# A change to a kernel

A Trainium2 kernel in raw Bass. Each change is traced through the code before it is run; then its result is given, and at the end why.

## The inputs

From the reference program:

~~~python
D_MODEL = 1024
BATCH = 1
SEQ = 256
DEPTH = 2
HG_HEADS = 4
HG_W = D_MODEL // 4
HG_DK = HG_W // HG_HEADS
ML_HEADS = 4
ML_W = D_MODEL // 4
ML_DH = ML_W // ML_HEADS
FX_HEADS = 8
FX_W = D_MODEL // 2
FX_DH = FX_W // FX_HEADS
D_MIX = HG_W + ML_W + FX_W
SPLIT_SIZES = (HG_W, HG_W, HG_W, HG_W, ML_W, ML_W, ML_W, ML_HEADS, ML_HEADS, ML_W, FX_W, FX_W, FX_W, FX_HEADS)
D_IN = 4 * HG_W + 4 * ML_W + 2 * ML_HEADS + 3 * FX_W + FX_HEADS
CONV_K = 4
CHUNK = 64
Q_BLOCK = 128
D_FF = ((8 * D_MODEL // 3 + 127) // 128) * 128
N_EXPERTS = 8
TOP_K = 2
D_FF_EXPERT = 7 * D_MODEL // 2
EXPERT_BLOCK = 256
N_DENSE = (DEPTH + 1) // 2
N_MOE = DEPTH // 2
EPS = 1e-6
kernel_name = "hymba_style_hgrn2_mlstm_fox_moe"
_drawn_inputs = setup_inputs
def setup_inputs(seed: int = 0) -> dict:
    key = jax.random.key(seed)
    ks = jax.random.split(key, 24)
    f32 = jnp.float32
    def nrm(k, shape, scale):
        return jax.random.normal(k, shape, f32) * scale
    return {
        "x": nrm(ks[0], (BATCH, SEQ, D_MODEL), 1.0),
        "attn_norm": 1.0 + nrm(ks[1], (DEPTH, D_MODEL), 0.02),
        "w_in": nrm(ks[2], (DEPTH, D_MODEL, D_IN), D_MODEL ** -0.5),
        "hgrn_lb": nrm(ks[3], (DEPTH, HG_W), 0.5),
        "hgrn_norm": 1.0 + nrm(ks[4], (DEPTH, HG_W), 0.02),
        "mlstm_conv": nrm(ks[5], (DEPTH, CONV_K, 2 * ML_W), CONV_K ** -0.5),
        "mlstm_b_i": nrm(ks[6], (DEPTH, ML_HEADS), 0.1),
        "mlstm_b_f": jnp.linspace(3.0, 6.0, ML_HEADS, dtype=f32)[None, :] + nrm(ks[7], (DEPTH, ML_HEADS), 0.1),
        "mlstm_norm": 1.0 + nrm(ks[8], (DEPTH, ML_W), 0.02),
        "fox_b_f": jnp.linspace(1.0, 6.0, FX_HEADS, dtype=f32)[None, :] + nrm(ks[9], (DEPTH, FX_HEADS), 0.1),
        "w_out": nrm(ks[10], (DEPTH, D_MIX, D_MODEL), D_MIX ** -0.5),
        "ffn_norm": 1.0 + nrm(ks[11], (DEPTH, D_MODEL), 0.02),
        "dense_w_gate": nrm(ks[12], (N_DENSE, D_MODEL, D_FF), D_MODEL ** -0.5),
        "dense_w_up": nrm(ks[13], (N_DENSE, D_MODEL, D_FF), D_MODEL ** -0.5),
        "dense_w_down": nrm(ks[14], (N_DENSE, D_FF, D_MODEL), D_FF ** -0.5),
        "router": nrm(ks[15], (N_MOE, D_MODEL, N_EXPERTS), D_MODEL ** -0.5),
        "moe_w_gate": nrm(ks[16], (N_MOE, N_EXPERTS, D_MODEL, D_FF_EXPERT), D_MODEL ** -0.5),
        "moe_w_up": nrm(ks[17], (N_MOE, N_EXPERTS, D_MODEL, D_FF_EXPERT), D_MODEL ** -0.5),
        "moe_w_down": nrm(ks[18], (N_MOE, N_EXPERTS, D_FF_EXPERT, D_MODEL), D_FF_EXPERT ** -0.5),
        "final_norm": 1.0 + nrm(ks[19], (D_MODEL,), 0.02),
    }
def setup_inputs(seed=0):
    import zlib
    import numpy as np
    out = dict(_drawn_inputs(seed))
    spreads = {}
    factors = {'hgrn_norm': 7.991,
     'mlstm_b_i': 64.0,
     'mlstm_norm': 4.786,
     'final_norm': 22.561,
     'ffn_norm': 2.864}
    for name, (base, spread) in spreads.items():
        noise = np.random.default_rng([zlib.crc32(name.encode()), seed]).standard_normal(out[name].shape)
        drawn = base * np.exp(spread * noise) if base else spread * noise
        out[name] = __import__('jax').numpy.asarray(drawn.astype(out[name].dtype))
    for name, factor in factors.items():
        out[name] = (out[name] * factor).astype(out[name].dtype)
    return out
~~~

## The kernel

This version passes the check below. Parts that the changes do not touch are left out, as marked.

~~~python
from contextlib import ExitStack
import concourse.bass as bass
# ... lines 3 to 8 stand in the diff
AX = mybir.AxisListType
EPS = 1e-6
BIG = 1e30
BANK = 512
def kernel_body(nc, x, attn_norm, w_in, hgrn_lb, hgrn_norm, mlstm_conv, mlstm_b_i,
# ... lines 14 to 16 left out
    _, SEQ, D = x.shape
    DEPTH = w_in.shape[0]
    T = SEQ // P
    KD = D // P
    HW = hgrn_norm.shape[1]
    FW = D - 2 * HW
    DH = 64
    NH = HW // DH
# ... lines 25 to 27 left out
    NE = router.shape[2]
# ... lines 29 to 38 left out
    SLABS = [[(HF0, HW), (HQ0, HW)], [(MQ0, 2 * HW)], [(FQ0, FW)], [(FK0, FW)], [(FV0, FW)],
             [(MV0, HW), (MO0, HW)], [(HI0, 2 * HW)]]
    FEATURE_MAJOR = [True, True, True, True, False, False, False]
    NHALF = 2 * len(SLABS)
    STEPS = NHALF - 2
# ... lines 44 to 60 stand in the diff
            return ctx.enter_context(nc.sbuf_tensor(name, shape, dt))
        def sem(name):
            return ctx.enter_context(nc.semaphore(name))
        ps = [ctx.enter_context(nc.psum_tensor(f"bank{i}", [P, BANK], F32)) for i in range(8)]
# ... lines 65 to 72 stand in the diff
        PT = last_slot[:, 3072:4096]
        OM = last_slot[:, 0:1024].rearrange("p (t h d) -> p t h d", t=T, h=2 * NH)
        SQ = last_slot[:, 1024:2048].rearrange("p (t h d) -> p t h d", t=T, h=2 * NH)
# ... lines 76 to 98 stand in the diff
        MM = sb("MM", [P, 2 * P])
        LM = sb("LM", [P, 8, P])
        SEL = sb("SEL", [NH, NH, P])
        mhalf = sb("mhalf", [P, 2 * NH])
        PR = sb("PR", [68, P])
        PC = sb("PC", [P, 68])
# ... lines 105 to 108 left out
        LB = sb("LB", [P, 5, 2])
# ... lines 110 to 120 left out
        PCa = PC[:, 0:16].rearrange("p (l c) -> p l c", l=DEPTH)
        PCf = PC[:, 16:32].rearrange("p (l c) -> p l c", l=DEPTH)
        PCc = PC[:, 32:64].rearrange("p (l j c) -> p l j c", l=DEPTH, j=CK)
# ... lines 124 to 149 stand in the diff
        s_prT = sem("param_rows_turned")
        s_pc = sem("param_cols_ready")
        s_lb = sem("lower_bound_steps")
# ... lines 153 to 157 left out
        s_xt = sem("normalised_turned")
        s_hT = sem("hT_ready")
        s_res = sem("residual_added")
# ... lines 161 to 189 left out
        s_S = sem("attn_scores")
# ... lines 191 to 223 left out
        s_rt = sem("routing_steps")
        s_rx = sem("routing_exp")
        s_rk = sem("routing_ranks")
# ... lines 227 to 243 stand in the diff
        s_gi = sem("mlstm_g_turned")
        s_fr = sem("residual_final")
# ... lines 246 to 251 stand in the diff
        RT_DIFF = RT_CHOSEN + 1
        block = ctx.enter_context(nc.Block())
        @block.sync
        def _(sp):
            sp.dma_start(X[:, :, :], x[0].rearrange("(t p) d -> p t d", p=P)).then_inc(s_x, 16)
            sp.dma_start(PR[0:16, :], attn_norm.rearrange("l (c p) -> (l c) p", p=P)).then_inc(s_par, 16)
            sp.dma_start(PR[16:32, :], ffn_norm.rearrange("l (c p) -> (l c) p", p=P)).then_inc(s_par, 16)
            sp.dma_start(PR[32:64, :], mlstm_conv.rearrange("l j (c p) -> (l j c) p", p=P)).then_inc(s_par, 16)
            sp.dma_start(PR[64:68, :], hgrn_lb.rearrange("l (c p) -> (l c) p", p=P)).then_inc(s_par, 16)
            for l in range(DEPTH):
                for src, c0, n in ((mlstm_b_i, 0, NH), (mlstm_b_f, NH, NH), (fox_b_f, 2 * NH, NFH)):
                    sp.dma_start(GB[:, l, c0:c0 + n], src[l:l + 1, :].to_broadcast([P, n])).then_inc(s_par, 16)
                wi = w_in[l].rearrange("(k p) n -> p k n", p=P)
                sp.dma_start(WG[:, l, :, 0:2 * NH], wi[:, :, MI0:MI0 + 2 * NH]).then_inc(s_par, 16)
                sp.dma_start(WG[:, l, :, 2 * NH:16], wi[:, :, FF0:FF0 + NFH]).then_inc(s_par, 16)
            def slot(s, k, n):
                return ring[:, s * SLOT:s * SLOT + k * n].rearrange("p (k n) -> p k n", k=k)
            released = {}
            def claim(u):
                if u - RING in released:
                    sp.wait_ge(*released[u - RING])
                return u % RING
            def columns(u, w, pieces):
                s, at = claim(u), 0
# ... lines 276 to 285 left out
            for l in range(DEPTH):
                u = unit_base[l]
                for i, pieces in enumerate(SLABS):
                    columns(u + i, w_in[l], pieces)
                    released[u + i] = (s_pp, NHALF * l + 2 * i + 2)
                    if l == 0 and i == 0:
                        for ll in range(DEPTH):
                            sp.dma_start(HNG[:, ll, 0:HW], hgrn_norm[ll:ll + 1, :].to_broadcast([P, HW])).then_inc(s_par, 16)
                            sp.dma_start(HNG[:, ll, HW:], mlstm_norm[ll:ll + 1, :].to_broadcast([P, HW])).then_inc(s_par, 16)
                        sp.dma_start(RW[:, :, :], router[0].rearrange("(k p) e -> p k e", p=P)).then_inc(s_par, 16)
# ... lines 296 to 300 left out
                if l == 0:
                    for c0, n in DCH:
                        columns(u, dense_w_gate[0], [(c0, n)])
                        columns(u + 1, dense_w_up[0], [(c0, n)])
                        rows(u + 2, dense_w_down[0], c0, n)
                        blocks = (c0 + n) // P
# ... lines 307 to 337 stand in the diff
            sp.wait_ge(s_lg, 1)
            sp.dma_start(fgain, final_norm.rearrange("(a d) -> a d", a=1).to_broadcast([P, D])).then_inc(s_fg, 16)
            for t in range(T):
                sp.wait_ge(s_fin, t + 1)
                sp.dma_start(out[0, t * P:(t + 1) * P, :], XN[:, t, :]).then_inc(s_out, 16)
            sp.wait_ge(s_out, 16 * T)
        @block.gpsimd
        def _(pool):
# ... lines 346 to 350 left out
            def select(ap, op, pattern, base, mult, fill):
                pool.wait_ge(s_cst, n[0])
                done(pool.affine_select(out=ap, in_=ap, compare_op=op, fill=fill, base=base,
                                        pattern=pattern, channel_multiplier=mult))
# ... lines 355 to 390 left out
            for l in range(DEPTH):
# ... lines 392 to 395 left out
                for k in range(1, LEVELS):
# ... lines 397 to 402 left out
                    pool.tensor_tensor(KDk[:, k % 2, :], HK[:, :], DX[:, k % 2, :], ALU.mult).then_inc(s_kd, 1)
                pool.wait_ge(s_gr, l + 1)
                pool.tensor_scalar(G2[:, :, NH:, :], G2[:, :, NH:, :], 0.5, 0.5, ALU.mult, ALU.add).then_inc(s_g2, 1)
                pool.wait_ge(s_g2, 2 * l + 1)
                g2 = G2[:, :, :, :].rearrange("p t h d -> p t (h d)")
                pool.tensor_tensor(g2, g2, HNG[:, l, :].unsqueeze(1).to_broadcast([P, T, 2 * HW]), ALU.mult).then_inc(s_g2, 1)
                for t in range(T):
                    pool.wait_ge(s_hs, T * l + t + 1)
                    pool.tensor_scalar(hs[:, 1, t, :], hs[:, 0, t, :], 1.0 / DH, EPS, ALU.mult, ALU.add).then_inc(s_hr0, 1)
                    pool.wait_ge(s_hr0, T * l + t + 1)
                    pool.tensor_tensor(hs[:, 1, t, :], hs[:, 1, t, :], mhalf[:, :], ALU.pow).then_inc(s_hr, 1)
                inv_rms(2 * l + 1)
            inv_rms(2 * DEPTH)
        NCONST = consts[0]
        @block.scalar
        def _(act):
            def square_sums(i):
                if i == 0:
                    act.wait_ge(s_x, 16)
                elif i < 2 * DEPTH:
                    act.wait_ge(s_res, 4 * i)
                for t in range(T):
                    if i == 2 * DEPTH:
                        pass
                    act.activation(XN[:, t, :], X[:, t, :], ACT.Square, accum_out=st[:, i, 0, t:t + 1]).then_inc(s_ss, 1)
            def evacuate(l, i):
                act.wait_ge(s_pp, NHALF * l + i + 1)
                b = ps[i % 2]
                two = b[:, :].rearrange("p (c t) -> p c t", c=2)
                t = i % 2
                if i == 0:
                    act.copy(FZ, b[:, :]).then_inc(s_pe, 1)
                elif i == 1:
                    act.copy(HQ[:, :], b[:, :]).then_inc(s_pe, 1)
                elif i in (2, 3):
                    act.wait_ge(s_pad, l + 1)
                    act.copy(MR[:, 2 * t:2 * t + 2, CK - 1:], two).then_inc(s_pe, 1)
                elif i in (4, 5):
                    act.mul(FQ[:, 2 * t:2 * t + 2, :], two, SCALE).then_inc(s_pe, 1)
                elif i in (6, 7):
                    act.copy(FK[:, 2 * t:2 * t + 2, :], two).then_inc(s_pe, 1)
                elif i in (8, 9):
                    act.copy(FV[:, t, :], b[:, :]).then_inc(s_pe, 1)
                elif i in (10, 11):
                    act.copy(VM[:, t, :, 0:DH], b[:, 0:HW].rearrange("p (h d) -> p h d", h=NH))
                    act.copy(G2[:, t, NH:, :], b[:, HW:].rearrange("p (h d) -> p h d", h=NH)).then_inc(s_pe, 1)
# ... lines 449 to 489 left out
            for l in range(DEPTH):
# ... lines 491 to 501 left out
                else:
                    for c in range(2):
                        ins = act.activation(HK[:, 256 * c:256 * c + 256], NK[:, 256 * c:256 * c + 256], ACT.Exp,
                                             scale=-1.0, bias=LB[:, 3, c:c + 1])
# ... lines 506 to 531 left out
                act.activation(G2[:, :, NH:, :], G2[:, :, NH:, :], ACT.Tanh, scale=0.5).then_inc(s_gr, 1)
                act.wait_ge(s_ho, l + 1)
                act.copy(OM[:, :, 0:NH, :], ps[0][:, :].rearrange("p (t h d) -> p t h d", t=T, h=NH)).then_inc(s_oc, 1)
# ... lines 535 to 543 left out
                act.copy(mixT[:, 0:4, 0:P], ps[3][:, :].rearrange("p (c t) -> p c t", c=4)).then_inc(s_me, 1)
                square_sums(2 * l + 1)
                if l == 0:
                    for i in range(DFF // P):
                        act.wait_ge(s_gu, i + 1)
                        if i >= 4:
                            act.wait_ge(s_ht, i - 3)
# ... lines 551 to 575 stand in the diff
        def _(dve):
            def bc(ap, shape):
                return ap.to_broadcast(shape)
            def normalise(i):
                dve.wait_ge(s_rms, i + 1)
                for t in range(T):
                    dve.tensor_scalar(XN[:, t, :], X[:, t, :], st[:, i, 1, t:t + 1], None, ALU.mult).then_inc(s_xn, 1)
            def turned(i, gain):
                for b in range(4):
                    t, c = b // 2, 4 * (b % 2)
                    dve.wait_ge(s_xt, 4 * i + b + 1)
                    dve.tensor_tensor(hT[:, c:c + 4, t * P:(t + 1) * P], ps[b][:, :].rearrange("p (c t) -> p c t", c=4),
                                      bc(gain[:, c:c + 4].unsqueeze(2), [P, 4, P]), ALU.mult).then_inc(s_hT, 1)
            def add_residual(ready):
                for n in range(2):
                    for t in range(T):
                        ready(n, t)
                        xs = X[:, t, n * BANK:(n + 1) * BANK]
# ... lines 594 to 667 left out
            for l in range(DEPTH):
# ... lines 669 to 756 left out
                for t in range(T):
                    dve.wait_ge(s_sq, T * l + t + 1)
                    dve.tensor_reduce(hs[:, 0, t, :], SQ[:, t, :, :], AX.X, ALU.add).then_inc(s_hs, 1)
                for t in range(T):
                    dve.wait_ge(s_hr, T * l + t + 1)
                    dve.wait_ge(s_oh, T * (l + 1))
                    dve.tensor_tensor(OM[:, t, :, :], OM[:, t, :, :], bc(hs[:, 1, t, :].unsqueeze(2), [P, 2 * NH, DH]),
                                      ALU.mult).then_inc(s_on, 1)
                    dve.wait_ge(s_on, T * l + t + 1)
                    dve.wait_ge(s_g2, 2 * l + 2)
                    dve.tensor_tensor(OM[:, t, :, :], OM[:, t, :, :], G2[:, t, :, :], ALU.mult).then_inc(s_og, 1)
                dve.wait_ge(s_mt, T * l + 2)
                dve.tensor_copy(mixT[:, 0:4, P:SEQ], ps[0][:, :].rearrange("p (c t) -> p c t", c=4)).then_inc(s_me1, 1)
                add_residual(lambda n, t: dve.wait_ge(s_wo, 4 * l + 2 * n + t + 1))
                normalise(2 * l + 1)
                turned(2 * l + 1, PCf[:, l, :])
                if l == 0:
                    for i in range(DFF // P):
                        dve.wait_ge(s_sg, i + 1)
                        if i >= 4:
# ... lines 777 to 782 stand in the diff
                step[0] += 1
                dve.wait_ge(s_rt, step[0])
            def row(r):
                return RT[:, r, :].rearrange("p (t e) -> p t e", t=T)
            def top(src, eq, cs, first, v):
# ... lines 788 to 827 left out
            def by_job(dst, src):
                then(dve.tensor_tensor(oh[1], oh[0], bc(src.unsqueeze(1), full), ALU.mult))
                then(dve.tensor_reduce(dst, oh[1], AX.X, ALU.add))
            by_job(JB[:, 2, :], cidx[:, 1, :])
            then(dve.tensor_copy(jobs[:, 0:16], JB[:, 2, :]))
            dve.tensor_copy(jobs[:, 16:17], JB[:, 1, 15:16]).then_inc(s_jl, 1)
# ... lines 834 to 865 stand in the diff
            for t in range(T):
                dve.wait_ge(s_xn, 2 * (2 * DEPTH) + t + 1)
                dve.tensor_tensor(XN[:, t, :], XN[:, t, :], fgain, ALU.mult).then_inc(s_fin, 1)
        @block.tensor
        def _(pe):
            def turn(i):
                for b in range(4):
                    t, c0 = b // 2, 4 * (b % 2)
# ... lines 874 to 876 left out
                    ins.then_inc(s_xt, 1)
            def wslot(s, k, n):
                return ring[:, s * SLOT:s * SLOT + k * n].rearrange("p (k n) -> p k n", k=k)
            def unit(u, k, n):
                pe.wait_ge(w_loaded[u % RING], LOADED * (u // RING + 1))
                return wslot(u % RING, k, n)
            def project(l, i):
# ... lines 884 to 888 left out
                if FEATURE_MAJOR[s]:
                    for f in range(2):
                        c0 = (2 * (i % 2) + f) * P
# ... lines 892 to 922 left out
            def attn_scores(l, g):
                if g == 0:
                    pe.wait_ge(s_e0, 8 * (l + 1))
                    pe.wait_ge(s_pe, NHALF * l + 8)
                    pe.wait_ge(s_ls, 2 * l + 2)
                else:
                    pe.wait_ge(s_ex, 3 * l + g)
                heads = range(NFH) if g == 0 else range(4 * (g - 1), 4 * g)
                w, qt = (P, 0) if g == 0 else (SEQ, 1)
                for h in heads:
                    p, c = h % 2, h // 2
                    r = slice(DH * p, DH * p + DH)
                    o = ps[4 + p][:, (c * w) % BANK:(c * w) % BANK + w]
                    nlf = GA[:, 2, :, 2 * NH + h:2 * NH + h + 1]
                    pe.matmul(o, FQ[r, c, qt * P:(qt + 1) * P], FK[r, c, 0:w], start=True, stop=False)
                    if g:
                        pe.matmul(o[:, P:], nlf[:, 1, :].to_broadcast([P, P]), UO[:, 0:P], start=False, stop=False,
                                  skip_group_check=True)
                    pe.matmul(o[:, w - P:], ident[:, :], NM[:, :], start=False, stop=False, skip_group_check=True)
                    ins = pe.matmul(o, nlf[:, 0, :].to_broadcast([P, P]), UO[:, 0:w], start=False, stop=True)
                ins.then_inc(s_S, 1)
# ... lines 944 to 971 left out
            for l in range(DEPTH):
# ... lines 973 to 984 left out
                pe.matmul(ps[7][:, 36:40], UO[:, 0:P], GA[:, 1, 1, NH:2 * NH], start=False, stop=True).then_inc(s_cb, 1)
                for k in range(STEPS):
# ... lines 987 to 992 left out
                    if k == 2:
# ... lines 994 to 997 left out
                        for h in range(NH):
                            ins = pe.matmul(ps[4 + h // 2][:, (h % 2) * SEQ:(h % 2 + 1) * SEQ], SEL[:, h, :], gT[:, :],
                                            start=True, stop=True)
                        ins.then_inc(s_gb, 1)
                    if k < LEVELS:
                        level(l, k)
                    if k >= 9:
                        attn_apply(l, k - 9)
                    if 7 <= k < 10:
                        attn_scores(l, k - 7) if k == 7 else None
                    if 8 <= k < 11:
                        attn_turn(l, k - 8)
                    if 8 <= k < 10:
                        attn_scores(l, k - 7)
                    if k == 10:
                        pe.wait_ge(s_mc, l + 1)
                        pe.wait_ge(s_lc, LEVELS * (l + 1))
                        for h in range(NH):
                            c, p = h // 2, h % 2
                            r = slice(DH * p, DH * p + DH)
# ... lines 1018 to 1067 left out
                if l == 0:
                    NB = DFF // P
                    ub = len(SLABS) + 2
                    def down(i):
# ... lines 1072 to 1092 left out
                    down(NB - 2)
                    down(NB - 1)
            for t in range(T):
                for k in range(KD):
# ... lines 1097 to 1102 stand in the diff
            pe.matmul(ps[7][:, 40:48], UO[:, P:], m[0], start=True, stop=False)
# ... lines 1104 to 1166 stand in the diff
def kernel(**inputs):
    import numpy as _np
    import concourse.bacc as _bacc
# ... lines 1170 to 1177 left out
    shape = _np.shape(inputs['x'])
# ... lines 1179 to 1182 left out
~~~

## The check

Each version is built for the chip and then run in the instruction-level simulator with its race detector on. The run must end, and the outputs must be finite and agree with the reference within bounds. A version can fail by a data race, a semaphore race, a deadlock, NaN or inf, wrong values, a read of memory that it has not written, or a refusal by the build. The simulator fills memory that was never written with NaN and refuses most reads of bytes that still belong to an earlier tile. The race detector takes semaphore waits and drains, with what follows from them, as order. Queue order serves between TensorE's matmuls and transposes, except in the row-tile case below; on another engine it does not order a compute instruction's write after an earlier compute instruction's read, whatever the distance. It also counts as data races, when nothing orders them, two engines on one PSUM bank and 32-partition quadrant, reads included; two matmuls from different row tiles of one tiling mode into one bank and quadrant; and two Pool instructions in which different Q7 cores both read or both write the same 16 partitions, the cores being counted from each operand's start partition. A wait on an engine's compute instruction covers its earlier compute instructions. Most reads of SBUF or PSUM bytes last written under another tensor's name are refused, padding included.

## Change 1, to the kernel above

~~~diff
--- before.py
+++ after.py
@@ -3,6 +3,7 @@
 from concourse import mybir
 P = 128
 F32 = mybir.dt.float32
+F32R = mybir.dt.float32r
 I32 = mybir.dt.int32
 ALU = mybir.AluOpType
 ACT = mybir.ActivationFunctionType
@@ -44,17 +45,27 @@
     LEVELS = 9
     SLOT = KD * BANK
     RING = 6
-    ERING = RING + 1
     DCH = [(c, min(BANK, DFF - c)) for c in range(0, DFF, BANK)]
     ECH = [(c, BANK) for c in range(0, FE, BANK)]
     LAYER_UNITS = [len(SLABS) + 2 + 3 * len(DCH), len(SLABS) + 2]
     unit_base = [0, LAYER_UNITS[0]]
     UNITS = sum(LAYER_UNITS)
-    JOB_UNITS = 3 * len(ECH)
-    assert UNITS % RING == 0 and JOB_UNITS % ERING == 0
+    NCH = len(ECH)
+    ORDER = []
+    for c in range(NCH):
+        ORDER += [("gate", c, 0), ("gate", c, 1), ("up", c, 0), ("up", c, 1)]
+        if c:
+            ORDER += [("down", c - 1, 0), ("down", c - 1, 1)]
+    ORDER += [("down", NCH - 1, 0), ("down", NCH - 1, 1)]
+    AT = {piece: q for q, piece in enumerate(ORDER)}
+    NPC = len(ORDER)
+    PIECE = SLOT // 2
+    RAW = 7
+    SPLIT = 3
+    assert UNITS % RING == 0 and NPC % RAW == 0 and NPC % SPLIT == 0
     LOADED = 32
-    PER_JOB = JOB_UNITS // ERING
-    uses_before = [UNITS // RING] * RING + [0]
+    SHARED = 42240
+    MAXJOBS = NE + 2 * SEQ // (P + 1)
     NCAND = 2 * NE
     with ExitStack() as ctx:
         def sb(name, shape, dt=F32):
@@ -65,8 +76,19 @@
         X = sb("X", [P, T, D])
         XN = sb("XN", [P, T, D])
         hT = sb("hT", [P, KD, SEQ])
-        ring = sb("ring", [P, ERING * SLOT])
-        last_slot = ring[:, RING * SLOT:ERING * SLOT]
+        shared = -(-nc.sbuf_base // 32) * 32
+        sb("arena", [P, SHARED])
+        taken = {"layers": 0, "experts": 0}
+        def phase(which, name, shape, dt=F32):
+            at = taken[which]
+            n = 1
+            for d in shape[1:]:
+                n *= d
+            taken[which] = at + (n + 7) // 8 * 8
+            assert taken[which] <= SHARED, (which, name)
+            return nc.alloc_sbuf_tensor_at(name, shape, dt, offset=shared + 4 * at)
+        ring = phase("layers", "ring", [P, RING * SLOT])
+        last_slot = phase("layers", "attention", [P, 4096])
         FQ = last_slot[:, 0:1024].rearrange("p (c t) -> p c t", c=4)
         FK = last_slot[:, 1024:2048].rearrange("p (c t) -> p c t", c=4)
         FV = last_slot[:, 2048:3072].rearrange("p (t n) -> p t n", t=T)
@@ -76,23 +98,23 @@
         XNf = XN[:, :, :].rearrange("p t d -> p (t d)")
         FZ, TMP, LS, NK = (XNf[:, i * 512:(i + 1) * 512] for i in range(4))
         PP = [XNf[:, g * 1024:(g + 1) * 1024] for g in range(2)]
-        HQ = sb("HQ", [P, 512])
-        HK = sb("HK", [P, 512])
-        LF = sb("LF", [P, 512])
-        B = sb("B", [P, 512])
-        DX = sb("DX", [P, 2, 512])
-        QD = sb("QD", [P, 2, 512])
-        KDk = sb("KDk", [P, 2, 512])
-        SC = sb("SC", [P, 2, 4, P])
-        SX = sb("SX", [P, 2, 2, P])
-        HV = sb("HV", [P, T, HW])
-        MC = sb("MC", [P, 4, SEQ])
-        ER = sb("ER", [P, NH * 384])
+        HQ = phase("layers", "HQ", [P, 512])
+        HK = phase("layers", "HK", [P, 512])
+        LF = phase("layers", "LF", [P, 512])
+        B = phase("layers", "B", [P, 512])
+        DX = phase("layers", "DX", [P, 2, 512])
+        QD = phase("layers", "QD", [P, 2, 512])
+        KDk = phase("layers", "KDk", [P, 2, 512])
+        SC = phase("layers", "SC", [P, 2, 4, P])
+        SX = phase("layers", "SX", [P, 2, 2, P])
+        HV = phase("layers", "HV", [P, T, HW])
+        MC = phase("layers", "MC", [P, 4, SEQ])
+        ER = phase("layers", "ER", [P, NH * 384])
         MR = ER[:, 0:4 * (SEQ + 3)].rearrange("p (c t) -> p c t", c=4)
         E = ER[:, :].rearrange("p (c q n) -> p c q n", c=2, q=2)
-        VM = sb("VM", [P, T, NH, DH + 1])
-        G2 = sb("G2", [P, T, 2 * NH, DH])
-        mixT = sb("mixT", [P, KD, SEQ])
+        VM = phase("layers", "VM", [P, T, NH, DH + 1])
+        G2 = phase("layers", "G2", [P, T, 2 * NH, DH])
+        mixT = phase("layers", "mixT", [P, KD, SEQ])
         ident = sb("ident", [P, P])
         UO = sb("UO", [P, 2 * P])
         NM = sb("NM", [P, P])
@@ -124,26 +146,38 @@
         PCl = PC[:, 64:68].rearrange("p (l c) -> p l c", l=DEPTH)
         SG = [XNf[:, i * 256:(i + 1) * 256] for i in range(4)]
         HT = [XNf[:, 1024 + i * 256:1280 + i * 256] for i in range(4)]
-        xeT = MC[:, :, :].rearrange("p a b -> p (a b)").rearrange("p (c s) -> p c s", c=KD)
-        hid = [HV[:, :, :].rearrange("p a b -> p (a b)"), HQ[:, :]]
-        hidT = [HK[:, :], LF[:, :]]
-        ye = mixT[:, 0:4, :].rearrange("p a b -> p (a b)")
-        sil = [DX[:, 0, :], DX[:, 1, :]]
-        selS = mixT[:, 4, :].rearrange("p (t s) -> p t s", t=T)
-        selG = mixT[:, 5, :].rearrange("p (t s) -> p t s", t=T)
-        selGT = mixT[:, 6, :]
+        raw = phase("experts", "raw", [P, RAW, PIECE])
+        high = phase("experts", "high", [P, SPLIT, PIECE], F32R)
+        low = phase("experts", "low", [P, SPLIT, PIECE], F32R)
+        XGh = phase("experts", "XGh", [P, T, D], F32R)
+        XGl = phase("experts", "XGl", [P, T, D], F32R)
+        egain = phase("experts", "egain", [P, D])
+        xeh = phase("experts", "xeh", [P, KD, P], F32R)
+        xel = phase("experts", "xel", [P, KD, P], F32R)
+        sil = phase("experts", "sil", [P, 2, BANK])
+        hid = phase("experts", "hid", [P, 2, BANK])
+        hdh = phase("experts", "hdh", [P, 2, BANK], F32R)
+        hdl = phase("experts", "hdl", [P, 2, BANK], F32R)
+        yeh = phase("experts", "yeh", [P, D], F32R)
+        yel = phase("experts", "yel", [P, D], F32R)
+        selS = phase("experts", "selS", [P, T, P])
+        selR = phase("experts", "selR", [P, T, P], F32R)
+        selT = phase("experts", "selT", [P, SEQ], F32R)
+        gcol = phase("experts", "gcol", [P, T])
+        gslot = phase("experts", "gslot", [P, 1])
         fgain = hT[:, 0:4, :].rearrange("p a b -> p (a b)")
         iota = sb("iota", [P, P])
         cidx = sb("cidx", [P, 2, 16])
-        RT = sb("RT", [P, 12, 16])
+        RT = phase("experts", "RT", [P, 12, 16])
         RV = sb("RV", [P, 8, T])
-        RC = sb("RC", [P, 4, T, 16])
-        OH = QD[:, 0, :].rearrange("p (i n) -> p i n", i=2)
+        RC = phase("experts", "RC", [P, 4, T, 16])
+        OH = phase("experts", "OH", [P, 2, 256])
         JB = sb("JB", [P, 5, 16])
         jobs = sb("jobs", [P, 32], I32)
         s_x = sem("x_loaded")
         s_par = sem("params_loaded")
-        w_loaded = [sem(f"slot{i}_loaded") for i in range(ERING)]
+        w_loaded = [sem(f"slot{i}_loaded") for i in range(RING)]
+        raw_loaded = [sem(f"raw{i}_loaded") for i in range(RAW)]
         s_fg = sem("final_gain_loaded")
         s_out = sem("out_stored")
         s_cst = sem("consts_ready")
@@ -227,17 +261,25 @@
         s_jl = sem("job_list")
         s_sel = sem("job_selection")
         s_gx = sem("job_gathered")
-        s_xe = sem("job_tokens")
-        s_sgT = sem("job_selection_turned")
-        s_sgc = sem("job_selection_copied")
-        s_eg = sem("expert_gate")
-        s_eu = sem("expert_up")
+        s_sT = sem("job_selection_turned")
+        s_sTc = sem("job_selection_copied")
+        s_eg0 = sem("expert_gain_loaded")
+        s_xg = sem("tokens_with_gain")
+        s_xgh = sem("tokens_high")
+        s_xgl = sem("tokens_low")
+        s_hi = sem("piece_high")
+        s_lo = sem("piece_low")
+        s_used = sem("piece_used")
+        s_xh = sem("job_tokens_high")
+        s_xl = sem("job_tokens_low")
         s_es = sem("expert_silu")
         s_eh = sem("expert_hidden")
         s_et = sem("expert_hidden_turned")
-        s_ec = sem("expert_hidden_copied")
-        s_ed = sem("expert_down")
-        s_ey = sem("expert_out_copied")
+        s_hh = sem("expert_hidden_high")
+        s_hl = sem("expert_hidden_low")
+        s_yz = sem("expert_out_cleared")
+        s_yh = sem("expert_out_high")
+        s_yl = sem("expert_out_low")
         s_cz = sem("expert_combined")
         s_ca = sem("expert_added")
         s_me1 = sem("mix_turned_copied_tile1")
@@ -246,6 +288,10 @@
         s_fin = sem("final_scaled")
         def halves(ap, k):
             return ap.rearrange("p (n m) -> p n m", m=2 ** k)
+        def nth_piece(j, q):
+            return NPC * j + q + 1
+        def nth_use(j, q):
+            return NPC * j + q + 1 + SPLIT
         consts = []
         NPAR = 16 * (4 + 5 * DEPTH + 2 * DEPTH + 1)
         RT_CHOSEN = 13
@@ -307,31 +353,29 @@
                         released[u] = released[u + 1] = (s_gu, blocks)
                         released[u + 2] = (s_dd, blocks)
                         u += 3
-            def job_released(i, j):
-                sp.wait_ge((s_eg, s_eu, s_ed)[i % 3], j * len(ECH) + i // 3 + 1)
             def job(j, e):
-                for i in range(JOB_UNITS):
-                    s = i % ERING
-                    c0, n = ECH[i // 3]
-                    if i >= ERING:
-                        job_released(i - ERING, j)
-                    elif not isinstance(j, int):
-                        job_released(i + JOB_UNITS - ERING, j - 1)
-                    elif s < RING:
-                        claim(UNITS + s)
+                for q, (kind, c, h) in enumerate(ORDER):
+                    c0, n = ECH[c]
+                    if q >= RAW or not isinstance(j, int):
+                        sp.wait_ge(s_lo, nth_piece(j, q - RAW))
                     else:
-                        sp.wait_ge(s_res, 12)
-                    if i % 3 < 2:
-                        w = (moe_w_gate, moe_w_up)[i % 3]
-                        src = w[0, bass.ds(e, 1), :, c0:c0 + n].rearrange("o (k p) n -> p (o k) n", p=P)
-                        dst = slot(s, KD, n)
+                        claim(UNITS + q // 2)
+                    if kind == "down":
+                        m = n // 2
+                        src = moe_w_down[0, bass.ds(e, 1), c0 + h * m:c0 + (h + 1) * m, :]
+                        k = m // P
                     else:
-                        src = moe_w_down[0, bass.ds(e, 1), c0:c0 + n, :].rearrange("o (j p) n -> p (o j) n", p=P)
-                        dst = slot(s, n // P, D)
-                    sp.dma_start(dst, src).then_inc(w_loaded[s], LOADED)
+                        m = D // 2
+                        w = moe_w_gate if kind == "gate" else moe_w_up
+                        src = w[0, bass.ds(e, 1), h * m:(h + 1) * m, c0:c0 + n]
+                        k = m // P
+                    sp.dma_start(raw[:, q % RAW, :].rearrange("p (k n) -> p k n", k=k),
+                                 src.rearrange("o (k p) n -> p (o k) n", p=P)).then_inc(raw_loaded[q % RAW], 16)
             job(0, 0)
+            sp.wait_ge(s_res, 12)
+            sp.dma_start(egain[:, :], ffn_norm[DEPTH - 1:DEPTH, :].to_broadcast([P, D])).then_inc(s_eg0, 16)
             sp.wait_ge(s_jl, 1)
-            njobs = sp.value_load(jobs[0:1, 16:17], min_val=2, max_val=NCAND)
+            njobs = sp.value_load(jobs[0:1, 16:17], min_val=2, max_val=MAXJOBS)
             with sp.Fori(1, njobs) as j:
                 e = sp.value_load(jobs[0:1, bass.ds(j, 1)], min_val=0, max_val=NE - 1)
                 job(j, e)
@@ -551,25 +595,48 @@
                         act.activation(SG[i % 4], ps[i % 4][:, 0:SEQ], ACT.Silu).then_inc(s_sg, 1)
             act.wait_ge(s_rt, RT_DIFF)
             act.activation(RV[:, 3, :], RV[:, 2, :], ACT.Exp).then_inc(s_rx, 1)
+            def tokens_high(j):
+                for b in range(2):
+                    act.wait_ge(s_gx, 2 * j + b + 1)
+                    act.copy(xeh[:, 4 * b:4 * b + 4, :], ps[2 + b][:, :].rearrange("p (c s) -> p c s", c=4)).then_inc(s_xh, 1)
+            def out_high(j):
+                act.wait_ge(s_sTc, j + 1)
+                for n in range(2):
+                    act.activation(yeh[:, n * BANK:(n + 1) * BANK], ps[4 + n][:, :], ACT.Copy,
+                                   scale=gslot[:, 0:1]).then_inc(s_yh, 1)
+            act.wait_ge(s_xg, T)
+            for t in range(T):
+                act.copy(XGh[:, t, :], XN[:, t, :]).then_inc(s_xgh, 1)
+            tokens_high(0)
             act.wait_ge(s_jl, 1)
-            njobs = act.value_load(jobs[0:1, 16:17], min_val=2, max_val=NCAND)
-            NCH = len(ECH)
+            njobs = act.value_load(jobs[0:1, 16:17], min_val=2, max_val=MAXJOBS)
             with act.Fori(0, njobs) as j:
-                act.wait_ge(s_sgT, j + 1)
-                act.copy(selGT, ps[4][:, 0:SEQ]).then_inc(s_sgc, 1)
-                for c in range(NCH):
-                    act.wait_ge(s_eg, j * NCH + c + 1)
-                    if c >= 2:
-                        act.wait_ge(s_eh, j * NCH + c - 1)
-                    act.activation(sil[c % 2], ps[2 * (c % 2)][:, :], ACT.Silu).then_inc(s_es, 1)
-                    if c >= 1:
-                        act.wait_ge(s_et, j * NCH + c)
-                        act.copy(hidT[(c - 1) % 2], ps[6][:, :]).then_inc(s_ec, 1)
-                act.wait_ge(s_et, j * NCH + NCH)
-                act.copy(hidT[(NCH - 1) % 2], ps[6][:, :]).then_inc(s_ec, 1)
-                for n in range(2):
-                    act.wait_ge(s_ed, j * NCH + NCH)
-                    act.copy(ye[:, n * BANK:(n + 1) * BANK], ps[4 + n][:, :]).then_inc(s_ey, 1)
+                for q in range(NPC):
+                    act.wait_ge(raw_loaded[q % RAW], 16 * (NPC // RAW) * j + 16 * (q // RAW + 1))
+                    act.wait_ge(s_used, nth_use(j, q - SPLIT))
+                    act.copy(high[:, q % SPLIT, :], raw[:, q % RAW, :]).then_inc(s_hi, 1)
+                    p = q - (SPLIT - 1)
+                    if q == SPLIT - 1:
+                        act.wait_ge(s_used, nth_use(j, -1))
+                        out_high(j)
+                    if q == 9:
+                        act.wait_ge(s_sT, j + 1)
+                        act.copy(gslot[:, :], ps[7][:, SEQ:SEQ + 1])
+                        act.copy(selT[:, :], ps[7][:, 0:SEQ]).then_inc(s_sTc, 1)
+                    if p >= 0 and ORDER[p][0] == "gate" and ORDER[p][2] == 1:
+                        c = ORDER[p][1]
+                        act.wait_ge(s_used, nth_use(j, p))
+                        if c >= 2:
+                            act.wait_ge(s_eh, NCH * j + c - 1)
+                        act.activation(sil[:, c % 2, :], ps[2 * (c % 2)][:, :], ACT.Silu).then_inc(s_es, 1)
+                        if c:
+                            act.wait_ge(s_et, NCH * j + c)
+                            act.copy(hdh[:, (c - 1) % 2, :], ps[6][:, :]).then_inc(s_hh, 1)
+                act.wait_ge(s_et, NCH * j + NCH)
+                act.copy(hdh[:, (NCH - 1) % 2, :], ps[6][:, :]).then_inc(s_hh, 1)
+                tokens_high(j + 1)
+            act.wait_ge(s_used, nth_use(njobs - 1, NPC - 1))
+            out_high(njobs)
             act.wait_ge(s_fr, 1)
             square_sums(2 * DEPTH)
         @block.vector
@@ -777,6 +844,13 @@
                             dve.wait_ge(s_dd, i - 3)
                         dve.tensor_tensor(HT[i % 4], SG[i % 4], ps[i % 4][:, SEQ:2 * SEQ], ALU.mult).then_inc(s_ht, 1)
                     add_residual(lambda n, t: dve.wait_ge(s_dd, DFF // P))
+            dve.wait_ge(s_eg0, 16)
+            for t in range(T):
+                dve.wait_ge(s_xt, 4 * (2 * DEPTH - 1) + 4)
+                dve.tensor_tensor(XN[:, t, :], XN[:, t, :], egain[:, :], ALU.mult).then_inc(s_xg, 1)
+            for t in range(T):
+                dve.wait_ge(s_xgh, t + 1)
+                dve.tensor_tensor(XGl[:, t, :], XN[:, t, :], XGh[:, t, :].bitcast(F32), ALU.subtract).then_inc(s_xgl, 1)
             step = [0]
             def then(ins):
                 ins.then_inc(s_rt, 1)
@@ -834,32 +908,68 @@
             for q in range(2):
                 for t in range(T):
                     by_job(RC[:, 2 + q, t, :], RC[:, q, t, :])
+            def select(j):
+                for t in range(T):
+                    slot_of = RC[:, 2, t, bass.ds(j, 1)]
+                    dve.tensor_scalar(selS[:, t, :], iota[:, :], slot_of, None, ALU.is_equal)
+                    dve.tensor_scalar(selR[:, t, :], iota[:, :], slot_of, None, ALU.is_equal)
+                    ins = dve.tensor_copy(gcol[:, t:t + 1], RC[:, 3, t, bass.ds(j, 1)])
+                ins.then_inc(s_sel, 1)
+            def tokens_low(j):
+                for b in range(2):
+                    dve.wait_ge(s_xh, 2 * j + b + 1)
+                    dve.tensor_tensor(xel[:, 4 * b:4 * b + 4, :], ps[2 + b][:, :].rearrange("p (c s) -> p c s", c=4),
+                                      xeh[:, 4 * b:4 * b + 4, :].bitcast(F32), ALU.subtract).then_inc(s_xl, 1)
+            def out_low(j):
+                for n in range(2):
+                    dve.wait_ge(s_yh, 2 * j + n + 1)
+                    v = slice(n * BANK, (n + 1) * BANK)
+                    dve.scalar_tensor_tensor(out=yel[:, v], in0=ps[4 + n][:, :], scalar=gslot[:, 0:1],
+                                             in1=yeh[:, v].bitcast(F32), op0=ALU.mult, op1=ALU.subtract).then_inc(s_yl, 1)
+            def add_results(j, i):
+                n, t = i // 2, i % 2
+                dve.wait_ge(s_cz, 4 * j + i + 1)
+                xs = X[:, t, n * BANK:(n + 1) * BANK]
+                dve.tensor_tensor(xs, xs, ps[7][:, :], ALU.add).then_inc(s_ca, 1)
+            def hidden_low(j, c):
+                dve.wait_ge(s_hh, NCH * j + c + 1)
+                dve.tensor_tensor(hdl[:, c % 2, :], ps[6][:, :], hdh[:, c % 2, :].bitcast(F32), ALU.subtract).then_inc(s_hl, 1)
+            dve.memset(gslot[:, :], 0.0)
+            dve.memset(selT[:, :].bitcast(F32), 0.0).then_inc(s_sTc, 1)
+            dve.wait_ge(s_rt, step[0])
+            select(0)
+            tokens_low(0)
             dve.wait_ge(s_jl, 1)
-            njobs = dve.value_load(jobs[0:1, 16:17], min_val=2, max_val=NCAND)
-            NCH = len(ECH)
+            njobs = dve.value_load(jobs[0:1, 16:17], min_val=2, max_val=MAXJOBS)
             with dve.Fori(0, njobs) as j:
-                dve.wait_ge(s_ca, 4 * j)
-                for t in range(T):
-                    slot_of = RC[:, 2, t, bass.ds(j, 1)]
-                    gate_of = RC[:, 3, t, bass.ds(j, 1)]
-                    dve.tensor_scalar(selS[:, t, :], iota[:, :], slot_of, None, ALU.is_equal)
-                    ins = dve.tensor_scalar(selG[:, t, :], iota[:, :], slot_of, gate_of, ALU.is_equal, ALU.mult)
-                ins.then_inc(s_sel, 1)
-                for b in range(2):
-                    dve.wait_ge(s_gx, 2 * j + b + 1)
-                    dve.tensor_tensor(xeT[:, 4 * b:4 * b + 4, :], ps[6 + b][:, :].rearrange("p (c s) -> p c s", c=4),
-                                      bc(PCf[:, 1, 4 * b:4 * b + 4].unsqueeze(2), [P, 4, P]), ALU.mult).then_inc(s_xe, 1)
-                for c in range(NCH):
-                    dve.wait_ge(s_es, j * NCH + c + 1)
-                    dve.wait_ge(s_eu, j * NCH + c + 1)
-                    if c >= 2:
-                        dve.wait_ge(s_et, j * NCH + c - 1)
-                    dve.tensor_tensor(hid[c % 2], sil[c % 2], ps[2 * (c % 2) + 1][:, :], ALU.mult).then_inc(s_eh, 1)
-                for n in range(2):
-                    for t in range(T):
-                        dve.wait_ge(s_cz, 4 * j + 2 * n + t + 1)
-                        xs = X[:, t, n * BANK:(n + 1) * BANK]
-                        dve.tensor_tensor(xs, xs, ps[2 * n + t][:, :], ALU.add).then_inc(s_ca, 1)
+                for q in range(NPC):
+                    dve.wait_ge(s_hi, nth_piece(j, q))
+                    dve.tensor_tensor(low[:, q % SPLIT, :], raw[:, q % RAW, :], high[:, q % SPLIT, :].bitcast(F32),
+                                      ALU.subtract).then_inc(s_lo, 1)
+                    p = q - (SPLIT - 1)
+                    if q == SPLIT - 1:
+                        out_low(j)
+                    if 0 <= p - 1 < 4:
+                        add_results(j, p - 1)
+                    if q == 20:
+                        dve.wait_ge(s_sT, j + 1)
+                        select(j + 1)
+                    if p >= 0 and ORDER[p][2] == 1:
+                        kind, c, _ = ORDER[p]
+                        if kind == "gate" and c:
+                            hidden_low(j, c - 1)
+                        if kind == "up":
+                            dve.wait_ge(s_es, NCH * j + c + 1)
+                            dve.wait_ge(s_used, nth_use(j, p))
+                            if c >= 2:
+                                dve.wait_ge(s_et, NCH * j + c - 1)
+                            dve.tensor_tensor(hid[:, c % 2, :], sil[:, c % 2, :], ps[2 * (c % 2) + 1][:, :], ALU.mult)\
+                                .then_inc(s_eh, 1)
+                hidden_low(j, NCH - 1)
+                tokens_low(j + 1)
+            out_low(njobs)
+            for i in range(4):
+                add_results(njobs, i)
             dve.memset(RV[:, 7, :], 0.0).then_inc(s_fr, 1)
             normalise(2 * DEPTH)
             dve.wait_ge(s_fg, 16)
@@ -1097,6 +1207,8 @@
                     ins = pe.matmul(ps[7][:, t * NE:(t + 1) * NE], hT[:, k, t * P:(t + 1) * P], RW[:, k, :],
                                     start=(k == 0), stop=(k == KD - 1))
             ins.then_inc(s_lg, 1)
+            pe.wait_ge(s_res, 12)
+            pe.matmul(ps[7][:, 64:66], ident[:, :], UO[:, 0:2], start=True, stop=True).then_inc(s_used, SPLIT)
             pe.wait_ge(s_rt, RT_CHOSEN)
             m = [RT[:, 10, t * NE:(t + 1) * NE] for t in range(T)]
             pe.matmul(ps[7][:, 32:40], UO[:, 0:P], m[0], start=True, stop=True)
@@ -1104,63 +1216,84 @@
             pe.matmul(ps[7][:, 40:48], UO[:, 0:P], m[1], start=False, stop=True)
             pe.matmul(ps[7][:, 48:56], UO[:, P:], m[0], start=True, stop=False)
             pe.matmul(ps[7][:, 48:56], UO[:, P:], m[1], start=False, stop=True).then_inc(s_rk, 1)
-            pe.wait_ge(s_jl, 1)
-            njobs = pe.value_load(jobs[0:1, 16:17], min_val=2, max_val=NCAND)
-            NCH = len(ECH)
-            with pe.Fori(0, njobs) as j:
-                def expert_unit(i, k, n):
-                    s = i % ERING
-                    pe.wait_ge(w_loaded[s], j * (PER_JOB * LOADED) + LOADED * (uses_before[s] + i // ERING + 1))
-                    return wslot(s, k, n)
-                def turn_hidden(c):
-                    pe.wait_ge(s_eh, j * NCH + c + 1)
-                    if c:
-                        pe.wait_ge(s_ec, j * NCH + c)
-                    for b in range(4):
-                        ins = pe.transpose(ps[6][:, b * P:(b + 1) * P], hid[c % 2][:, b * P:(b + 1) * P], ident[:, :])
-                    ins.then_inc(s_et, 1)
-                def expert_down(c):
-                    w = expert_unit(3 * c + 2, 4, D)
-                    pe.wait_ge(s_ec, j * NCH + c + 1)
-                    for b in range(4):
-                        for n in range(2):
-                            ins = pe.matmul(ps[4 + n][:, :], hidT[c % 2][:, b * P:(b + 1) * P], w[:, b, n * BANK:(n + 1) * BANK],
-                                            start=(c == 0 and b == 0), stop=(c == NCH - 1 and b == 3))
-                    ins.then_inc(s_ed, 1)
+            def gather(j):
                 pe.wait_ge(s_sel, j + 1)
                 for b in range(2):
                     for c in range(4):
+                        v = slice((4 * b + c) * P, (4 * b + c + 1) * P)
+                        for i, (g, t) in enumerate(((XGh, 0), (XGh, 1), (XGl, 0), (XGl, 1))):
+                            ins = pe.matmul(ps[2 + b][:, c * P:(c + 1) * P], g[:, t, v], selR[:, t, :],
+                                            start=(i == 0), stop=(i == 3))
+                    ins.then_inc(s_gx, 1)
+            def combine(j, i):
+                n, t = i // 2, i % 2
+                if i == 0:
+                    pe.wait_ge(s_yl, 2 * j + 2)
+                    pe.wait_ge(s_sTc, j + 1)
+                else:
+                    pe.wait_ge(s_ca, 4 * j + i)
+                st_ = selT[:, t * P:(t + 1) * P]
+                pe.matmul(ps[7][:, :], st_, yeh[:, n * BANK:(n + 1) * BANK], start=True, stop=False)
+                pe.matmul(ps[7][:, :], st_, yel[:, n * BANK:(n + 1) * BANK], start=False, stop=True).then_inc(s_cz, 1)
+            pe.wait_ge(s_xgl, T)
+            gather(0)
+            pe.wait_ge(s_jl, 1)
+            njobs = pe.value_load(jobs[0:1, 16:17], min_val=2, max_val=MAXJOBS)
+            with pe.Fori(0, njobs) as j:
+                def three(o, xh, xl, wh, wl, first, last):
+                    pe.matmul(o, xh, wh, start=first, stop=False)
+                    pe.matmul(o, xh, wl, start=False, stop=False)
+                    return pe.matmul(o, xl, wh, start=False, stop=last)
+                def turn_hidden(c):
+                    pe.wait_ge(s_eh, NCH * j + c + 1)
+                    if c:
+                        pe.wait_ge(s_hl, NCH * j + c)
+                    for b in range(4):
+                        ins = pe.transpose(ps[6][:, b * P:(b + 1) * P], hid[:, c % 2, b * P:(b + 1) * P], ident[:, :])
+                    ins.then_inc(s_et, 1)
+                for q, (kind, c, h) in enumerate(ORDER):
+                    if q == AT["down", NCH - 1, 0]:
+                        turn_hidden(NCH - 1)
+                        gather(j + 1)
+                    if (kind, h) == ("gate", 0):
+                        if c == 0:
+                            pe.wait_ge(s_xl, 2 * j + 2)
+                        elif c >= 2:
+                            pe.wait_ge(s_eh, NCH * j + c - 1)
+                    if (kind, h) == ("down", 0):
+                        if c == 0:
+                            pe.wait_ge(s_yl, 2 * j + 2)
+                        pe.wait_ge(s_hl, NCH * j + c + 1)
+                    pe.wait_ge(s_lo, nth_piece(j, q))
+                    hi, lo = high[:, q % SPLIT, :], low[:, q % SPLIT, :]
+                    if kind == "down":
+                        for b in range(2):
+                            bb_ = 2 * h + b
+                            v = slice(bb_ * P, (bb_ + 1) * P)
+                            for n in range(2):
+                                w = slice(b * D + n * BANK, b * D + (n + 1) * BANK)
+                                ins = three(ps[4 + n][:, :], hdh[:, c % 2, v], hdl[:, c % 2, v], hi[:, w], lo[:, w],
+                                            c == 0 and bb_ == 0, c == NCH - 1 and bb_ == 3)
+                    else:
+                        o = ps[2 * (c % 2) + (kind == "up")][:, :]
+                        for k in range(4):
+                            w = slice(k * BANK, (k + 1) * BANK)
+                            ins = three(o, xeh[:, 4 * h + k, :], xel[:, 4 * h + k, :], hi[:, w], lo[:, w],
+                                        h == 0 and k == 0, h == 1 and k == 3)
+                    ins.then_inc(s_used, 1)
+                    if 1 <= q < 5:
+                        combine(j, q - 1)
+                    if q == 6:
+                        pe.wait_ge(s_ca, 4 * j + 4)
                         for t in range(T):
-                            ins = pe.matmul(ps[6 + b][:, c * P:(c + 1) * P], XN[:, t, (4 * b + c) * P:(4 * b + c + 1) * P],
-                                            selS[:, t, :], start=(t == 0), stop=(t == T - 1))
-                    ins.then_inc(s_gx, 1)
-                for t in range(T):
-                    ins = pe.transpose(ps[4][:, t * P:(t + 1) * P], selG[:, t, :], ident[:, :])
-                ins.then_inc(s_sgT, 1)
-                pe.wait_ge(s_xe, 2 * j + 2)
-                for c in range(NCH):
-                    for r in range(2):
-                        w = expert_unit(3 * c + r, KD, BANK)
-                        if r == 0 and c >= 2:
-                            pe.wait_ge(s_eh, j * NCH + c - 1)
-                        for k in range(KD):
-                            ins = pe.matmul(ps[2 * (c % 2) + r][:, :], xeT[:, k, :], w[:, k, :],
-                                            start=(k == 0), stop=(k == KD - 1))
-                        ins.then_inc((s_eg, s_eu)[r], 1)
-                        if c:
-                            if r == 0:
-                                turn_hidden(c - 1)
-                            else:
-                                if c == 1:
-                                    pe.wait_ge(s_sgc, j + 1)
-                                expert_down(c - 1)
-                turn_hidden(NCH - 1)
-                expert_down(NCH - 1)
-                for n in range(2):
-                    pe.wait_ge(s_ey, 2 * j + n + 1)
-                    for t in range(T):
-                        pe.matmul(ps[2 * n + t][:, :], selGT[:, t * P:(t + 1) * P], ye[:, n * BANK:(n + 1) * BANK],
-                                  start=True, stop=True).then_inc(s_cz, 1)
+                            pe.transpose(ps[7][:, t * P:(t + 1) * P], selS[:, t, :], ident[:, :])
+                        for t in range(T):
+                            ins = pe.matmul(ps[7][:, SEQ:SEQ + 1], selS[:, t, :], gcol[:, t:t + 1], start=(t == 0), stop=(t == T - 1))
+                        ins.then_inc(s_sT, 1)
+                    if (kind, h) == ("gate", 1) and c:
+                        turn_hidden(c - 1)
+            for i in range(4):
+                combine(njobs, i)
 _INS = ['x', 'attn_norm', 'w_in', 'hgrn_lb', 'hgrn_norm', 'mlstm_conv', 'mlstm_b_i', 'mlstm_b_f', 'mlstm_norm',
         'fox_b_f', 'w_out', 'ffn_norm', 'dense_w_gate', 'dense_w_up', 'dense_w_down', 'router', 'moe_w_gate',
         'moe_w_up', 'moe_w_down', 'final_norm']
~~~

### Trace

1. Hunks in order.
- F32R added.
- Ring drops from 7 slots to 6; ORDER, NPC, RAW=7 and SPLIT=3 are new.
- An `arena` of 42240 fp32 columns holds two overlapping sets of tensors, "layers" and "experts".
- Layer tensors move into it; the expert tensors are raw, high, low, XGh, XGl, egain and others; RT, RC and OH move too.
- `raw_loaded` and about fifteen job semaphores are new; `nth_piece` and `nth_use` are count helpers.
- SP: `job` loads half-size pieces; an `egain` load follows `job(0, 0)`.
- ACT: high parts, silu, and outputs one job late.
- DVE: gain product, low parts, selection, residual adds.
- PE: a two-column matmul into bank 7 that increments `s_used`, then gather, combine, and three-term products.

2. Constants. FE = 3584, so NCH = 7. ORDER has 7·4 + 7·2 = 42 entries; 42 % 7 = 0 and 42 % 3 = 0. DFF = 2816 gives 6 dense chunks, so LAYER_UNITS = [27, 9] and UNITS = 36, with 36 % 6 = 0. The assertions hold.

3. Space. The layers phase is ring 24576, attention 4096, HQ to B 2048, DX, QD and KDk 3072, SC 1024, SX 512, HV 512, MC 1024, ER 1536, VM 520, G2 1024 and mixT 2048: 41992 columns. The experts phase ends at 26624 (raw, high, low), 30720 (XGh, XGl), 31744 (egain), 33792 (xeh, xel), 37888 (sil, hid, hdh, hdl), 39936 (yeh, yel), 40704 (selections), 40720 (gcol, gslot), 40912 (RT), 41040 (RC), 41552 (OH). Both fit 42240. The old tensors replaced came to 41992 + 192 + 128 = 42312 columns, so SBUF use does not grow.

4. Does a raw load overwrite a live ring slot? Piece q < 7 covers half of slot q // 2, and `claim(UNITS + q // 2)` waits for the release of units 30 to 33, which are slabs of layer 1 counted by `s_pp`. Raw occupies columns 0 to 14335, slots 0 to 3. Each piece is covered by that claim.

5. Does ACT write `high` (14336 to 20479, slots 3.5 to 4) too early? The first copy waits for `nth_use(0, -3)` = 1. PE gives `s_used` 3 after `pe.wait_ge(s_res, 12)`, which is the third residual, the one after w_out of layer 1. The layers phase is over by then, so the copy is ordered after it.

6. The rotation of `high` and `low`. Piece q in job 0 waits for `s_used` >= q + 1, and piece q - 3 leaves `s_used` at 3 + (q - 3) + 1 = q + 1. For q = 41 this is 42, reached after piece 38. The counts agree, and across jobs 42·j carries them on.

7. SP for job 0, traced by hand. The condition is `if q >= RAW or not isinstance(j, int): sp.wait_ge(s_lo, nth_piece(j, q - RAW))`. `job(0, 0)` is called with an integer j, so pieces 0 to 6 take the claim branch and are loaded. Piece 7 waits for `s_lo` >= `nth_piece(0, 0)` = 1. Piece 8 waits for 2, and piece 41 for 35. SP cannot leave `job(0, 0)` until `s_lo` has reached 35.

8. Who increments `s_lo`? Only `low[:, q % SPLIT, :]` in DVE's `for q in range(NPC)`, inside `with dve.Fori(0, njobs) as j`. What must DVE pass before that loop? Its first new line after the last residual of the layers is `dve.wait_ge(s_eg0, 16)`. The gain products, the routing `then` steps, `select(0)`, `tokens_low(0)` and `dve.wait_ge(s_jl, 1)` come after it, and the loop last.

9. Who increments `s_eg0`? The printed increment is `sp.dma_start(egain[:, :], ...).then_inc(s_eg0, 16)`, and it stands after `job(0, 0)` and `sp.wait_ge(s_res, 12)` in SP's program. The semaphore is new in this change, so an unchanged line left out cannot increment it. The wait asks for the full 16, which only that load brings.

10. Does the cycle close? SP at piece 7 needs `s_lo` = 1. DVE needs `s_eg0` = 16 before any `s_lo`. SP issues the `s_eg0` load only after piece 41. Each engine runs its own instruction stream and they meet only through semaphores, as the Trainium skill's architecture page states, so SP cannot step past its stalled wait to the egain load. Neither side moves, on every schedule. The old code had no such edge: its job 0 waited on PE counts and on `s_res`, and nothing on PE or DVE needed a later SP instruction before giving them.

11. Could ACT or PE break it? ACT waits for `s_rt` >= RT_DIFF, and those steps are DVE's, after the stalled wait. PE stops at `pe.wait_ge(s_rt, RT_CHOSEN)` for the same reason. Pool has no printed increment of `s_lo` or `s_eg0`. All remain blocked, so the run cannot end.

12. The new matmul into bank 7. It writes `ps[7][:, 64:66]` just after the logits increment `s_lg`, and its only wait is `s_res` 12, long met. A reader of the logits in `ps[7][:, 0:16]` would be unordered with it, and the Trainium skill's PSUM page counts a TensorE write beside a VectorE read in one bank and quadrant as a collision even at disjoint columns. The reading line is left out. If it is one of DVE's routing steps, it lies behind the `s_eg0` wait, so this possible race would not be reached before the stall.

13. Expert banks. `gather(j + 1)` writes banks 2 and 3 after `turn_hidden(6)`, whose `s_eh` wait covers DVE's reading of chunk 5 from bank 3 and, through `s_es`, ACT's reading of bank 2. `combine` reuses bank 7 under `s_ca`, and the turn at q == 6 waits for `s_ca` 4·j + 4. These close.

14. First reads of new tensors. `selT` and `gslot` are cleared by DVE before the delayed first output. `out_high(0)` reads banks 4 and 5, which the layers wrote earlier, and multiplies by zero. XGh is copied before XGl is formed, under `s_xgh`. The operands have legal engines: each DVE subtraction takes at most one PSUM input, and ACT and DVE write the F32R tiles in SBUF. Nothing refused at build is evident.

15. Weighing. The layers phase runs to its end, then SP holds at piece 7 for `s_lo` while DVE holds for `s_eg0`, which SP would supply only later. This is certain on every schedule. The bank 7 overlap is real only if the logits reader is as it seems, and it would be met later. The forecast is a deadlock; the main doubt is an unseen refusal by the build or a report of the bank 7 overlap first.

Verdict before the run: it deadlocks (chance of passing: 3 in 100).

### Result

The version deadlocked.

~~~text
DeadlockException: Deadlock detected!
simulate(): machine quiescent with 32 timeline(s) still parked — deadlock:
  core 0 I-1139: parked on SemWait { wait: SyncWait { sync_type: semaphore, id: 192, ant_name: Some("routing_steps"), wait_mode: sem_ge_imm, wait_value: Some(14), wait_reg: None }, receive_overhead_ns: 8 }
  core 0 I-196: parked on SemWait { wait: SyncWait { sync_type: semaphore, id: 205, ant_name: Some("piece_low"), wait_mode: sem_ge_imm, wait_value: Some(1), wait_reg: None }, receive_overhead_ns: 0 }
  core 0 I-2005: parked on SemWait { wait: SyncWait { sync_type: semaphore, id: 200, ant_name: Some("expert_gain_loaded"), wait_mode: sem_ge_imm, wait_value: Some(16), wait_reg: None }, receive_overhead_ns: 11 }
  core 0 I-4198: parked on SemWait { wait: SyncWait { sync_type: semaphore, id: 192, ant_name: Some("routing_steps"), wait_mode: sem_ge_imm, wait_value: Some(13), wait_reg: None }, receive_overhead_ns: 29 }
[cut]
~~~

## Trying a fix

Step 10 found it: I-196 is SP at `piece_low` 1, I-2005 is DVE at `expert_gain_loaded` 16. The egain load must precede piece 7, yet follow `s_res` 12. Step 12's bank 7 matmul likely races the left-out logits read; it moves behind the `RT_CHOSEN` wait.

~~~diff
--- before.py
+++ after.py
@@ -357,4 +357,7 @@
                 for q, (kind, c, h) in enumerate(ORDER):
                     c0, n = ECH[c]
+                    if q == RAW and isinstance(j, int):
+                        sp.wait_ge(s_res, 12)
+                        sp.dma_start(egain[:, :], ffn_norm[DEPTH - 1:DEPTH, :].to_broadcast([P, D])).then_inc(s_eg0, 16)
                     if q >= RAW or not isinstance(j, int):
                         sp.wait_ge(s_lo, nth_piece(j, q - RAW))
@@ -373,6 +376,4 @@
                                  src.rearrange("o (k p) n -> p (o k) n", p=P)).then_inc(raw_loaded[q % RAW], 16)
             job(0, 0)
-            sp.wait_ge(s_res, 12)
-            sp.dma_start(egain[:, :], ffn_norm[DEPTH - 1:DEPTH, :].to_broadcast([P, D])).then_inc(s_eg0, 16)
             sp.wait_ge(s_jl, 1)
             njobs = sp.value_load(jobs[0:1, 16:17], min_val=2, max_val=MAXJOBS)
@@ -1208,7 +1209,7 @@
                                     start=(k == 0), stop=(k == KD - 1))
             ins.then_inc(s_lg, 1)
+            pe.wait_ge(s_rt, RT_CHOSEN)
             pe.wait_ge(s_res, 12)
             pe.matmul(ps[7][:, 64:66], ident[:, :], UO[:, 0:2], start=True, stop=True).then_inc(s_used, SPLIT)
-            pe.wait_ge(s_rt, RT_CHOSEN)
             m = [RT[:, 10, t * NE:(t + 1) * NE] for t in range(T)]
             pe.matmul(ps[7][:, 32:40], UO[:, 0:P], m[0], start=True, stop=True)
~~~

SP issues the egain load after raw pieces 0 to 6 and before its first wait on `s_lo`, so DVE can pass `s_eg0` and reach the low parts. The load is issued once and still waits for the layers to end. No routing step needs `s_used`, so moving the bank 7 matmul adds no cycle. Space and counts stay the same. The remaining doubt is a race or wrong values in the job loop, which has never run. Chance of passing: 72 in 100.

The patched version deadlocked.

~~~text
DeadlockException: Deadlock detected!
simulate(): machine quiescent with 24 timeline(s) still parked — deadlock:
  core 0 I-1139: parked on SemWait { wait: SyncWait { sync_type: semaphore, id: 192, ant_name: Some("routing_steps"), wait_mode: sem_ge_imm, wait_value: Some(14), wait_reg: None }, receive_overhead_ns: 8 }
  core 0 I-1141: parked on DeviceAcquire { device: Engine { engine: Activation, component: WAIT_STAGE }, role: OTHER, parts: DeviceParts { mask: 65535, mode: 0 } }
  core 0 I-1142: parked on DeviceAcquire { device: Engine { engine: Activation, component: WAIT_STAGE }, role: OTHER, parts: DeviceParts { mask: 65535, mode: 0 } }
  core 0 I-1144: parked on DeviceAcquire { device: Engine { engine: Activation, component: WAIT_STAGE }, role: OTHER, parts: DeviceParts { mask: 65535, mode: 0 } }
[cut]
~~~

### A second try, on top of the first

`piece_low` and `expert_gain_loaded` are absent from the printed part; the rest is cut. A second cycle, hidden by the first, now shows. I-1139 is ACT's `act.wait_ge(s_rt, RT_DIFF)`, RT_DIFF being 14, and the ACT lines parked after it queue behind it. Only DVE's `then` steps raise `s_rt`. Change 1 put `dve.wait_ge(s_xgh, t + 1)` before those steps, while ACT raises `s_xgh` only after the RT_DIFF wait and the Exp. So DVE waits for ACT's copies and ACT waits for DVE's routing. One repair lets the XGh copies run before the RT_DIFF wait. They need only `s_xg`, which DVE gives before it waits for `s_xgh`, so moving ACT's block up is enough.

~~~diff
--- before.py
+++ after.py
@@ -595,4 +595,7 @@
                             act.wait_ge(s_ht, i - 3)
                         act.activation(SG[i % 4], ps[i % 4][:, 0:SEQ], ACT.Silu).then_inc(s_sg, 1)
+            act.wait_ge(s_xg, T)
+            for t in range(T):
+                act.copy(XGh[:, t, :], XN[:, t, :]).then_inc(s_xgh, 1)
             act.wait_ge(s_rt, RT_DIFF)
             act.activation(RV[:, 3, :], RV[:, 2, :], ACT.Exp).then_inc(s_rx, 1)
@@ -606,7 +609,4 @@
                     act.activation(yeh[:, n * BANK:(n + 1) * BANK], ps[4 + n][:, :], ACT.Copy,
                                    scale=gslot[:, 0:1]).then_inc(s_yh, 1)
-            act.wait_ge(s_xg, T)
-            for t in range(T):
-                act.copy(XGh[:, t, :], XN[:, t, :]).then_inc(s_xgh, 1)
             tokens_high(0)
             act.wait_ge(s_jl, 1)
~~~

DVE gives `s_xg` 2, ACT copies XGh, DVE forms XGl and then runs the routing steps that ACT and PE await, so this cycle is open. The copies stay ordered after the layers through `s_xg`. Traced by their counts, `s_used`, `s_hl`, `s_et` and `s_sel` also advance through a whole job. What remains is a race or wrong values in a job loop that the runs so far may not have reached. Chance of passing: 76 in 100.

The patched version passed the check.

The run confirms that both cycles are open and that the full check passes; the patched version was not run on a chip. The moves of the egain load and of the XGh copies cure the fault. Moving the bank 7 matmul, a guess at a left-out reader and tested by no run alone, adds order, but ACT's job loop already lay behind `RT_DIFF`. DVE's XGl subtraction could instead move behind the routing. The first try's "DVE can pass `s_eg0` and reach the low parts" is false: DVE then stopped at `s_xgh`.

## Why change 1 failed

The rule is the code's: an engine does not step past its own wait, so a wait may count only on instructions that can be reached without what stands behind it. The Trainium skill's architecture page has engines meet only through semaphores, so a chip would hang too.

Before the change, DVE had no wait on a load that SP issued after `job(0, 0)` in front of its part of the job loop (its wait for `s_fg` stood after that loop), and no wait on an ACT instruction from behind the `RT_DIFF` wait stood in front of the routing steps which that wait counts. ACT's `act.wait_ge(s_rt, RT_DIFF)` was therefore safe where it was.

The second fault breaks the same rule between ACT and DVE: a copy that DVE awaits before its routing may not stand behind an ACT wait for that routing. That either cycle alone stops the run is borne out for the second, since the run with only the first one cured deadlocked; the first alone was not run.

The trace in hindsight. The forecast was right. Steps 7 to 10 decided it. Step 14 gives the order of the two writes rightly but misses the second cycle: "XGh is copied before XGl is formed, under `s_xgh`" does not ask what ACT must pass before the copy. Step 11 named that ACT wait without following it, and the first try's run showed the cost. Step 12 rested on a left-out reader of the logits; the patched version puts that matmul behind the `RT_CHOSEN` wait, and whether it raced in its old place is not run. The result settles the doubt about a refusal by the build: the program reached the simulator.

To carry over. When a load or a compute step is placed after a loop or a wait on one engine, list what that loop or wait counts on and check that its givers do not first need the later instruction; do the same for each new wait, through every engine that it leads to, since one cycle can hide a second.
